# A change to a kernel

A Trainium2 kernel in raw Bass. Each change is traced through the code before it is run; then its result is given, and at the end why.

## The inputs

From the reference program:

~~~python
D_MODEL = 1024
BATCH = 1
SEQ = 512
DEPTH = 2
N_A = DEPTH // 2
N_B = DEPTH - N_A
PLE_DIM = 256
N_HEADS = 16
HEAD_DIM = 64
ROPE_DIM = 32
QK_DIM = HEAD_DIM + ROPE_DIM
Q_LORA = 384
KV_LORA = 256
MIX_WIDTH = N_HEADS * HEAD_DIM
MLA_IN = Q_LORA + KV_LORA + ROPE_DIM + MIX_WIDTH
SB_IN = 2 * MIX_WIDTH
ROPE_THETA = 10000.0
Q_BLOCK = 128
EPS = 1e-6
N_A_LAYERS = DEPTH // 2
N_B_LAYERS = DEPTH - N_A_LAYERS
CHUNK = 128
A_EXPAND = 2
A_WIDTH = A_EXPAND * D_MODEL
A_GROUPS = 16
A_GROUP_DIM = A_WIDTH // A_GROUPS
N_Q_HEADS = D_MODEL // HEAD_DIM
N_KV_HEADS = max(1, N_Q_HEADS // 8)
Q_PER_KV = N_Q_HEADS // N_KV_HEADS
B_WIDTH = N_Q_HEADS * HEAD_DIM
KV_WIDTH = N_KV_HEADS * HEAD_DIM
WINDOW = 128
EPS_2 = 1e-5
_drawn_inputs = setup_inputs
def setup_inputs(seed=0):
    out = dict(first_inputs(seed))
    for name, value in second_inputs(seed + 1).items():
        if name != "x":
            out[name + "_2"] = value
    return out
def setup_inputs(seed=0):
    import zlib
    import numpy as np
    out = dict(_drawn_inputs(seed))
    spreads = {}
    factors = {'mla_ln_g': 8.0,
     'mla_q_norm_g': 8.0,
     'mla_kv_norm_g': 8.0,
     'mla_q_head_g': 8.0,
     'mla_k_head_g': 8.0,
     'kv_ln_g': 8.0,
     'sb_ln_g': 8.0,
     'a_norm_g_2': 8.0,
     'a_ln_g_2': 31.36,
     'a_ln_b_2': 28.855,
     'a_bs_2': 8.0,
     'kv_norm_g_2': 23.258,
     'b_kv_2': 19.404,
     'b_norm_g_2': 21.512,
     'b_bq_2': 8.0,
     'b_sinks_2': 182.264,
     'final_norm_g_2': 20.359}
    for name, (base, spread) in spreads.items():
        noise = np.random.default_rng([zlib.crc32(name.encode()), seed]).standard_normal(out[name].shape)
        drawn = base * np.exp(spread * noise) if base else spread * noise
        out[name] = __import__('jax').numpy.asarray(drawn.astype(out[name].dtype))
    for name, factor in factors.items():
        out[name] = (out[name] * factor).astype(out[name].dtype)
    return out
~~~

## The kernel

This version passes the check below. Parts that the changes do not touch are left out, as marked.

~~~python
import numpy as np
from contextlib import ExitStack
import concourse.bass as bass
from concourse import mybir
F32 = mybir.dt.float32
F32R = mybir.dt.float32r
I32 = mybir.dt.int32
ALU = mybir.AluOpType
ACT = mybir.ActivationFunctionType
AX = mybir.AxisListType
P = 128
T = 512
MB = T // P
D = 1024
KD = D // P
HEADS = 16
PAIRS = HEADS // 2
HD = 64
# ... lines 19 to 54 left out
    at, cols = 0, {}
# ... lines 56 to 65 left out
class Chain:
# ... lines 67 to 76 left out
    def begin(self, i, first, per):
        self.n0, self.per, self.off = self.n, per, (i - first) * per
    def end(self, count):
        assert self.n - self.n0 == self.per, (self.n - self.n0, self.per)
        self.n, self.off = self.n0 + self.per * count, 0
# ... lines 82 to 85 left out
def build(nc, ctx, ins, out, cols):
    sems = {}
    def S(name):
        if name not in sems:
            sems[name] = ctx.enter_context(nc.semaphore(name))
        return sems[name]
    base = 16512
    at = [base]
# ... lines 94 to 105 left out
    sg = keep("sg", [P, KD, T])
# ... lines 107 to 115 left out
    ident_r = keep("ident_r", [P, P], F32R)
# ... lines 117 to 120 left out
    window_r = keep("window_r", [P, 2 * P], F32R)
# ... lines 122 to 130 left out
    def put(name, shape, kb, dt=F32, of=None):
        off = (R2 if of is None else of) + int(kb * 1024)
        assert of is not None or off + int(np.prod(shape[1:])) * 4 <= nc.sbuf_usable_end, name
        return nc.alloc_sbuf_tensor_at(name, shape, dt, offset=off)
    ps = [nc.alloc_psum_tensor(f"ps{b}", [P, T], F32) for b in range(8)]
# ... lines 136 to 143 left out
    q_tok = put("q_tok", [P, MB, HEADS * QK], 20)
    kv_tok = put("kv_tok", [P, MB, HEADS, 2 * HD], 44)
# ... lines 146 to 169 left out
    def head_rows(s, other=False):
        return slice(HD * (s ^ other), HD * (s ^ other) + HD)
# ... lines 172 to 177 left out
    wsT = put("wsT", [P, GROUPS, P], 64)
    ws_tok = put("ws_tok", [P, GROUPS, P], 72)
    bs_all = put("bs_all", [P, GROUPS, P], 72)
    v_ring = [put(f"v_ring{s}", [P, MB, P], 80 + 2 * s) for s in range(2)] + [put(f"v_ring{2 + s}", [P, MB, P], 2 * s, of=SGM) for s in range(2)]
    ln_g, ln_b = put("ln_g", [P, GW], 0, of=SG), put("ln_b", [P, GW], 8, of=SG)
    yh, yl = put("yh", [P, GROUPS, T], 32, F32R), put("yl", [P, GROUPS, T], 0, F32R)
# ... lines 184 to 194 stand in the diff
    cos2, sin2 = put("cos2", [P, MB, HD], 83), put("sin2", [P, MB, HD], 84)
    sink = put("sink", [P, HEADS], 85)
    out_tok = put("out_tok", [P, MB, D], 32)
    sm = [0]
    def little(*shape):
        n = int(np.prod(shape))
# ... lines 201 to 209 left out
    q_ss, k_ss = little(HEADS, MB), little(HEADS, MB)
# ... lines 211 to 216 left out
    minus_half = little(HEADS * MB)
# ... lines 218 to 226 left out
    first_item, n_items = {}, 0
    for name, n in (("h_mla", 8), ("latent", 5), ("o_mla", 8), ("p0", 2), ("x0", 8), ("h_kv", 8), ("h_sb", 8), ("o_sb", 8),
                    ("p1", 2), ("x1", 8), ("h_g", 8), ("y", 16), ("h_bq", 8), ("h_bkv", 8), ("o_b", 8)):
        first_item[name] = n_items
        n_items += n
    def items(name, a=0, b=99):
        return [first_item[name] + k for k in range(a, b)]
    def source(s):
        return sum(max(0, min(s + 1 - first_item[name], n))
                   for name, n in (("latent", 5), ("p0", 2), ("x0", 8), ("p1", 2), ("x1", 8), ("y", 16)))
    ROUND = {"h_mla": 0, "h_kv": 1, "h_sb": 1, "h_g": 2, "h_bkv": 3, "h_bq": 3}
    def item(s):
        name = [n for n in first_item if first_item[n] <= s][-1]
        return name, s - first_item[name]
# ... lines 241 to 245 left out
    LINEARS = [
        Linear("mla_cq", w_in, 8, columns(0, 672, 336), True, A0, items("h_mla")),
        Linear("mla_gate", w_in, 8, columns(672, 1696), False, A0, items("h_mla")),
        Linear("q_up", ins["mla_w_q_up"][0], 3, columns(0, HEADS * QK, 4 * QK), True, CQ[:3], IQ),
# ... lines 250 to 302 left out
    W_SCORES, W_PROBS, W_OUT, W_Q = (4, 6), 0, 2, 3
    @block.sync
    def _(sp_):
# ... lines 306 to 308 left out
        def load(r, i=None):
            L, k0, nk, c0, w = loads[r]
# ... lines 311 to 332 left out
    def _(pe):
# ... lines 334 to 337 left out
        def group(L, g, i=None, before={}):
            G = L.group0 + g
            for l, last in ((0, "o_read"), (1, "o2_read")):
                if G == lin[f"out{l}"].group0 + 1:
                    pe.wait_ge(S(last), HEADS)
                    pe.wait_ge(S("src_ready"), source(first_item[f"p{l}"] + 1))
            if G == lin["out1"].group0 + 1:
                pe.wait_ge(S("ws_ok"), 4)
            if G == lin["b_out"].group0 + 1:
                pe.wait_ge(S("ow_read"), HEADS)
# ... lines 348 to 352 left out
            if G >= 2:
                pe.wait_ge(S(group_read[G - 2][0]), group_read[G - 2][1] + (0 if i is None else 8 * i))
# ... lines 355 to 362 left out
            for k in range(L.kt):
                r = L.load0 + g * L.lpg + k // 2
                if k % 2 == 0:
                    pe.wait_ge(S("lo_ready"), (r + 1) + (0 if i is None else 2 * L.lpg * i))
                pe.wait_ge(S("act_lo"), L.items[k] + 1)
# ... lines 368 to 379 left out
        def linear(name, r=None, before={}, late={}):
            L = lin[name]
            if name in LOOPED:
                with pe.Fori(0, L.n // 2) as i:
                    for g in range(2):
                        group(L, g, i)
            else:
                for g in range(L.n):
                    group(L, g, before=late if g == L.n - 1 else {} if g else before if r is None else norm(r, L.group0))
# ... lines 389 to 434 left out
        def to_T(s, ring, sem, bank=7):
# ... lines 436 to 477 left out
        def mla_pair(i, first=False, last=False):
# ... lines 479 to 503 left out
        mla_pair(0, first=True)
# ... lines 505 to 507 left out
        def on_the_way(l):
# ... lines 509 to 515 left out
            def spatial_weights():
                pe.wait_ge(S("o2_read"), HEADS)
                pe.wait_ge(S("src_ready"), source(first_item["p1"] + 1))
# ... lines 519 to 526 left out
        pe.wait_ge(S("pT_a"), HEADS)
# ... lines 528 to 545 left out
        def sb_tails(h, s):
            for j in reversed(range(MB)):
# ... lines 548 to 550 left out
                for k in range(j, MB):
                    n = T - k * P
                    to = ps[3 * s + b][:, c + (k - j) * P:c + (k - j) * P + n]
# ... lines 554 to 576 left out
        def first_scores():
# ... lines 578 to 581 left out
        linear("sb_q", late={6: first_scores})
# ... lines 583 to 597 left out
        with pe.Fori(1, PAIRS - 1) as i:
            for s in range(2):
                sb_step(2 * i + s, s, i)
        for s in range(2):
            sb_step(HEADS - 2 + s, s, PAIRS - 1, scores=False)
        sb_values(HEADS - 1, 1, PAIRS - 1)
        linear("out1", before=on_the_way(1))
# ... lines 605 to 609 left out
        with pe.Fori(0, GROUPS // 4) as i:
            for s in range(4):
# ... lines 612 to 615 left out
                for c in range(MB):
                    t = pe.matmul(ps[4 + s][:, c * P:(c + 1) * P], v_ring[s][:, c, :], wsT[:, bass.ds(g, 1), :],
                                  start=c == 0, stop=c == MB - 1, skip_group_check=True)
# ... lines 619 to 623 left out
        G = lin["b_gate"].group0
        assert G % 2 == 1
        def keys_and_q():
            pe.wait_ge(S(group_read[G][0]), group_read[G][1])
            pe.wait_ge(S("kv_dup"), 4)
            for e in range(2):
                for m in range(MB):
                    t = pe.transpose(ps[W_SCORES[1] + e][:, m * P:(m + 1) * P], k_dup[:, m, e, :], ident)
# ... lines 632 to 651 stand in the diff
                bank, c = ps[W_PROBS + j // 2], (j % 2) * 256
                t = pe.transpose(bank[:, c:c + P], pw[s][:, j, P:2 * P], ident)
                if j < MB - 1:
                    t = pe.transpose(bank[:, c + P:c + 2 * P], pw[s][:, j + 1, 0:P], ident)
            t.then_inc(S("wT_done"), 1)
        def win_values(h, s, e, first=False):
            pe.wait_ge(S("pwT_ok"), h + 1)
            if not first:
                pe.wait_ge(S("ow_read"), h)
            for j in range(MB):
                n = min(256, T - j * P)
                t = pe.matmul(ps[W_OUT][:, j * P:j * P + n], v_dup[:, e, j, :], pwT[s][:, j, 0:n],
                              start=j == 0, stop=j == MB - 1, skip_group_check=True)
# ... lines 665 to 702 stand in the diff
            pe.wait_ge(S("fin_ready"), k + 1)
            if k % 4 == 0:
                G = lin["b_out"].group0 + k // 4
                pe.wait_ge(S(group_read[G][0]), group_read[G][1])
            if k == 5:
                for n, (sem, count, t) in enumerate((("acc_done", 7 * 4 + 6, acc), ("sq_done", 8 * 4 + 8, sq[1]))):
                    pe.wait_ge(S(sem), count)
                    for m in range(MB):
                        last = pe.matmul(result_bank(3, 1)[:, T - MB + m:T - MB + m + 1], t[:, m * P:(m + 1) * P], ones[:, 0:1],
                                         start=n == m == 0, stop=n == 1, skip_group_check=True)
                last.then_inc(S("norm_done"), 1)
                pe.wait_ge(S("nrm_in"), 5)
            for m in range(MB):
                t = pe.transpose(result_bank(m, k // 4)[:, (k % 4) * P:(k % 4 + 1) * P], sg[:, k, m * P:(m + 1) * P], ident)
            t.then_inc(S("fin_T"), 1)
    @block.scalar
    def _(act):
        link = Chain(act, S("act_chain"))
# ... lines 721 to 725 left out
        def split(r, i=None):
            if r >= len(loads):
                return
            L, k0, nk, c0, w = loads[r]
            turn = 0 if i is None else i
# ... lines 731 to 733 left out
            act.activation(w_hi[r % 2][:, 0:nk, 0:w], stage[r % 4][:, 0:nk, 0:w], ACT.Copy).then_inc(S("hi_ready"), 1)
        def hi(s):
            src, h, _ = parts(s)
            name, k = item(s)
            if name in ROUND:
                act.wait_ge(S("x_new"), 8 * ROUND[name] + k + 1)
                act.activation(h, xT[:, k, :], ACT.Identity, scale=gain(name, k)).then_inc(S("act_hi"), 1)
            else:
                act.wait_ge(S("src_ready"), source(s))
                act.activation(h, src, ACT.Copy).then_inc(S("act_hi"), 1)
        def used(name):
            act.wait_ge(S("ring_used"), end_load(name))
        def group_done(L, g, i=None):
            act.wait_ge(S("ring_used"), L.load0 + (g + 1) * L.lpg + (0 if i is None else i * 2 * L.lpg))
        def linear(name, read=None, extra=(), first=None, further=False, near=False):
            L, extra = lin[name], list(extra)
            def reads(g, banks, i=None):
                if read:
                    if L.load0 + (g + 1) * L.lpg < len(loads):
                        group_done(L, g, i)
                    for n in banks:
                        read(L, g if i is None else g + 2 * i, n, ps[4 * ((L.group0 + g) % 2) + n])
            def groups(count, i=None):
                for g in range(count):
                    for j in range(L.lpg):
                        split_to(L.load0 + g * L.lpg + j + 1, i)
                        if g and j < 2:
                            reads(g - 1, range(4) if L.lpg == 1 else range(2 * j, 2 * j + 2), i)
                        if extra:
                            extra.pop(0)()
                end = L.load0 + count * L.lpg
                split_to(end + (0 if near else 1), i)
                if first:
                    first()
                reads(count - 1, range(2), i)
                if further:
                    split_to(end + 2, i)
                reads(count - 1, range(2, 4), i)
            if name in LOOPED:
                n = 3 if further else 1 if near else 2
                split_to(L.load0 + n - 1)
                assert ahead[0] == L.load0 + n
                with act.Fori(0, L.n // 2) as i:
                    ahead[0] = L.load0 + n
                    groups(2, i)
                ahead[0] = end_load(name) + n
            else:
                groups(L.n)
            assert not extra
# ... lines 783 to 789 left out
        def silu_gate(L, g, n, bank):
            k = 4 * g + n
            act.wait_ge(S(L.read), k + 1)
            act.activation(sg[:, k, :], sg[:, k, :], ACT.Silu).then_inc(S("sg_ready"), 1)
        def copy_to(t):
            def read(L, g, n, bank):
                act.activation(chunk(t, 4 * g + n), bank[:, :], ACT.Copy).then_inc(S(L.read), 1)
            return read
        def normed_rows(t, r):
            def read(L, g, n, bank):
                if g == 0 and n == 0:
                    act.wait_ge(S("nrm_ok"), r + 1)
                act.activation(t[:, n, g * T:(g + 1) * T], bank[:, :], ACT.Identity, scale=nrm[:, n:n + 1]).then_inc(S(L.read), 1)
# ... lines 803 to 814 left out
        def the_masks():
            act.wait_ge(S("masks_in"), 16)
            m0 = cols["neg_tri"][0]
            for t, name in ((neg_tri_r, "neg_tri"), (causal_r, "causal"), (strict_r, "strict_t"), (window_r, "window")):
                a, b = cols[name]
                act.activation(t[:, :], masks[:, a - m0:b - m0], ACT.Copy).then_inc(S("masks_ok"), 1)
            act.wait_ge(S("cst_in"), 16)
            act.activation(ident_r[:, :], ident, ACT.Copy).then_inc(S("masks_ok"), 1)
        def nothing():
# ... lines 824 to 829 left out
        def latent_squares():
            act.wait_ge(S("mla_cq_read"), 8)
            for m in range(MB):
                for (a, b), to in (((0, Q_LORA), lat_ss[:, m:m + 1]), ((Q_LORA, Q_LORA + KV_LORA), lat_ss[:, MB + m:MB + m + 1]),
                                   ((Q_LORA + KV_LORA, 672), kr_ss[:, m, :])):
                    last = act.activation(lat_sq[:, m, a:b], proj[:, m, a:b], ACT.Square, accum_out=to)
            last.then_inc(S("lat_sq"), 1)
# ... lines 837 to 852 left out
        def kv_read(L, g, n, bank):
            act.activation(kv_tok[:, n, 4 * g:4 * g + 4, :], bank[:, :].rearrange("p (h d) -> p h d", h=4), ACT.Identity,
                           scale=lat_ss[:, MB + n:MB + n + 1]).then_inc(S(L.read), 1)
# ... lines 856 to 862 left out
        def head_T(h, s, sem, to, g, ok, bank=7):
# ... lines 864 to 866 left out
            act.activation(to[s][0:QK, :], ps[bank][0:QK, :], ACT.Identity, scale=gain(g, 0, QK)).then_inc(S(ok), 1)
# ... lines 868 to 871 left out
        def probs(h, s, first=False, between=None):
            if not first:
                act.wait_ge(S("pT_done"), h)
            for r, j in enumerate(reversed(range(MB))):
# ... lines 876 to 880 left out
                scale = q_ss[:, h, j:j + 1] if isinstance(h, int) else q_ss[:, bass.ds(h, 1), j]
                act.activation(pr[:, QRY_COL[j]:QRY_COL[j] + n], ps[b][:, c:c + n], ACT.Exp, bias=nb[:, j:j + 1],
                               scale=scale, accum_out=ssum[:, j:j + 1]).then_inc(S("exp_done"), 1)
        def probs_T(h, first=False):
# ... lines 885 to 887 left out
            act.activation(prT[:, 0:T], ps[3][:, :], ACT.Copy).then_inc(S("pT_a"), 1)
        def o_hi(pair, buf, sem, name):
            act.wait_ge(S(sem), 2 * pair + 2)
            act.activation(chunk(buf, pair), tmp[0][:, :], ACT.Copy).then_inc(S("act_hi"), 1)
        def mla_pair(i, first=False, last=False):
# ... lines 893 to 909 left out
        mla_pair(0, first=True)
# ... lines 911 to 947 left out
        def soft(h, s, first=False):
# ... lines 949 to 962 left out
        def weights(h, s, first=False):
# ... lines 964 to 969 left out
        def sb_values(i, first=False):
# ... lines 971 to 973 left out
            act.activation(v_pair2[:, :, :], vs, ACT.Copy).then_inc(S("v2_ok"), 1)
        def q_twice(pair, s, kq):
            q = qT_sb[head_rows(s), pair, :] if isinstance(pair, int) else qT_sb[head_rows(s), bass.ds(pair, 1), :]
            act.activation(kq[1][s][head_rows(s, True), :], q, ACT.Copy).then_inc(S("q_twice"), 1)
        def sb_pair(i, first=False, second_last=False, last=False):
# ... lines 979 to 993 left out
            if not last and not second_last:
# ... lines 995 to 998 left out
            if not last:
# ... lines 1000 to 1005 left out
        linear("sb_q", extra=[nothing] * 6 + [first_soft, lambda: soft(0, 0, first=True)], near=True)
        sb_pair(0, first=True)
        with act.Fori(1, PAIRS - 2) as i:
            link.begin(i, 1, 8)
            sb_pair(i)
        link.end(PAIRS - 3)
        sb_pair(PAIRS - 2, second_last=True)
        sb_pair(PAIRS - 1, last=True)
        o_hi(PAIRS - 1, a0h, "o2_read", "o_sb")
        rest_of_layer(1, 2, "h_g")
        def v_read(L, g, n, bank):
            if g == 0 and n == 0:
                act.wait_ge(S("nrm_ok"), 3)
            act.activation(v_g[:, 4 * g:4 * g + 4, n, :], bank[:, :].rearrange("p (g d) -> p g d", g=4), ACT.Identity,
                           scale=nrm[:, n:n + 1]).then_inc(S(L.read), 1)
        def g_silu(L, g, n, bank):
# ... lines 1022 to 1026 left out
            for m in (n - 1, n):
                act.wait_ge(S("src_ready"), 4 * g + (m + source(first_item["y"])))
                act.activation(chunk(yh, 4 * g + m), tmp[m % 2][:, :], ACT.Copy).then_inc(S("act_hi"), 1)
        linear("g_v", v_read)
        linear("g_u", near=True)
        act.wait_ge(S("v_done"), 2 * MB)
        with act.Fori(0, GROUPS // 4) as i:
            for s in range(4):
                g = 4 * i + s
                act.wait_ge(S("sv_free"), g + 1)
                act.activation(v_ring[s][:, :, :], v_g[:, bass.ds(g, 1), :, :], ACT.Copy).then_inc(S("vr_ok"), 1)
        act.preload_act_table_set("silu_and_others")
        linear("g_g", g_silu, further=True)
        def x_square(r, after=None):
            def read(L, g, n, bank):
                k = 4 * g + n
                if after:
                    hi(first_item[after] + k)
                square(r, k)
                if not after:
                    act.activation(sg[:, k, :], xT[:, k, :], ACT.Identity, scale=gain("final", k)).then_inc(S("fin_ready"), 1)
            return read
# ... lines 1049 to 1059 stand in the diff
                act.wait_ge(S("wT_done"), h - 1)
            for n in range(MB):
                a = P if n == 0 else 0
                c = (n % 2) * 256
                act.activation(pw[s][:, n, a:256], ps[W_SCORES[s] + n // 2][:, c + a:c + 256], ACT.Exp, bias=nb_w[s][:, n:n + 1],
                               accum_out=ssum_w[s][:, n:n + 1])
            act.activation(es_w[s], es_w[s], ACT.Exp).then_inc(S("wexp_done"), 1)
        def win_probs_T(h, s):
            act.wait_ge(S("wT_done"), h + 1)
            if not (isinstance(h, int) and h < 2):
                act.wait_ge(S("ow_done"), h - 1)
# ... lines 1071 to 1099 stand in the diff
        act.wait_ge(S("nrm_ok"), 5)
        for h in range(2):
            act.wait_ge(S("fin_T"), 4 * h + 4)
            for m in range(2):
                act.activation(out_tok[:, m, h * T:(h + 1) * T], result_bank(m, h)[:, :], ACT.Identity, scale=nrm[:, m:m + 1])\
                   .then_inc(S("out_act"), 1)
    @block.vector
    def _(dve):
        link = Chain(dve, S("dve_chain"))
# ... lines 1109 to 1113 left out
        def split(r, i=None):
            if r >= len(loads):
                return
            L, k0, nk, c0, w = loads[r]
            dve.wait_ge(S("hi_ready"), r + 1 + (0 if i is None else 8 * i))
            dve.tensor_tensor(w_lo[r % 2][:, 0:nk, 0:w], stage[r % 4][:, 0:nk, 0:w], w_hi[r % 2][:, 0:nk, 0:w], ALU.subtract)\
               .then_inc(S("lo_ready"), 1)
        def lo(s):
# ... lines 1122 to 1124 left out
            if name in ROUND:
                dve.scalar_tensor_tensor(l, xT[:, k, :], gain(name, k), h, ALU.mult, ALU.subtract).then_inc(S("act_lo"), 1)
            else:
                dve.tensor_tensor(l, src, h, ALU.subtract).then_inc(S("act_lo"), 1)
        def tmp_free(name, k):
            if first_item[name] + k >= 2:
                dve.wait_ge(S("act_lo"), first_item[name] + max(k - 1, 0))
        def group_done(L, g, i=None):
            dve.wait_ge(S("ring_used"), L.load0 + (g + 1) * L.lpg + (0 if i is None else i * 2 * L.lpg))
        def linear(name, read=None, extra=(), then=None, first=None, further=False, near=False):
            L, extra = lin[name], list(extra)
            def reads(g, banks, i=None):
                if read:
                    if L.load0 + (g + 1) * L.lpg < len(loads):
                        group_done(L, g, i)
                    at = g if i is None else g + 2 * i
                    for n in banks:
                        read(L, at, n, ps[4 * ((L.group0 + g) % 2) + n])
                        if then and n % 2:
                            then(at, n - 1)
            def groups(count, i=None):
                for g in range(count):
                    for j in range(L.lpg):
                        split_to(L.load0 + g * L.lpg + j + 1, i)
                        if g and j < 2:
                            reads(g - 1, range(4) if L.lpg == 1 else range(2 * j, 2 * j + 2), i)
                        if extra:
                            extra.pop(0)()
                end = L.load0 + count * L.lpg
                split_to(end + (0 if near else 1), i)
                if first:
                    first()
                reads(count - 1, range(2), i)
                if further:
                    split_to(end + 2, i)
                reads(count - 1, range(2, 4), i)
            if name in LOOPED:
                n = 3 if further else 1 if near else 2
                split_to(L.load0 + n - 1)
                assert ahead[0] == L.load0 + n
                with dve.Fori(0, L.n // 2) as i:
                    ahead[0] = L.load0 + n
                    groups(2, i)
                ahead[0] = end_load(name) + n
            else:
                groups(L.n)
            assert not extra
# ... lines 1172 to 1180 left out
        def mean_square(r, eps, sums):
            dve.wait_ge(S("norm_done"), r + 1)
            dve.tensor_scalar(nrm, sums, 1.0 / D, eps, ALU.mult, ALU.add).then_inc(S("nrm_in"), 1)
# ... lines 1184 to 1194 left out
        def nothing():
            pass
        def normed_to(t, r, scale=None):
            def read(L, g, n, bank):
                dve.wait_ge(S("rstd_ok"), r + 1)
                k = 4 * g + n
                to = t[n % 2][:, :] if isinstance(t, list) else chunk(t, k)
                if isinstance(t, list):
                    dve.wait_ge(S("sgm_free"), k + 1)
                if scale is None:
                    ins = dve.tensor_tensor(to, bank[:, :], rstd[:, :], ALU.mult)
                else:
                    ins = dve.scalar_tensor_tensor(to, bank[:, :], scale, rstd[:, :], ALU.mult, ALU.mult)
                ins.then_inc(S(L.read), 1)
            return read
# ... lines 1210 to 1262 left out
        def normed_rows(t, bias=None):
            def read(L, g, n, bank):
                w = L.groups[g][1]
                c = g * L.groups[0][1]
                to, src, by = t[:, n, c:c + w], bank[:, 0:w], nrm[:, n:n + 1]
# ... lines 1268 to 1279 left out
        def latent(k):
# ... lines 1281 to 1283 left out
            dve.tensor_scalar(tmp[s % 2][:, :], ps[lat_bank(k)][:, :], gain("latent", k), None, ALU.mult).then_inc(S("src_ready"), 1)
        linear("mla_gate", normed_to(sg, 0), [nothing, latent_mean] + [nothing] * 4
               + [lambda: stream("latent", 0, 3, latent), lambda: stream("latent", 3, 5, latent)])
        def head_sums(ss, n, name, later=()):
            def read(L, g, m, bank):
# ... lines 1289 to 1291 left out
                to = ss[:, 4 * g:4 * g + 4, :]
# ... lines 1293 to 1296 left out
                if name == "q":
                    dve.tensor_scalar(to, to, 1e-6 * QK, None, ALU.add).then_inc(S("q_ss_in"), 1)
                else:
                    link(dve.tensor_tensor(to, to, kr_ss.rearrange("p m o -> p o m").to_broadcast([P, 4, MB]), ALU.add))
                    dve.tensor_scalar(to, to, 1.0 / QK, 1e-6, ALU.mult, ALU.add).then_inc(S("k_ss_in"), 1)
# ... lines 1302 to 1306 left out
        def maxima(h):
            def scaled(j, n):
                link.wait(n)
                scale = q_ss[:, h, j:j + 1] if isinstance(h, int) else q_ss[:, bass.ds(h, 1), j]
                dve.scalar_tensor_tensor(nb[:, j:j + 1], mx[:, j:j + 1], -1.0, scale, ALU.mult, ALU.mult).then_inc(S("nb_done"), 1)
            last = None
            for r, j in enumerate(reversed(range(MB))):
# ... lines 1314 to 1318 left out
                last = (j, n)
            scaled(*last)
        def normalize(h):
            for r, j in enumerate(reversed(range(MB))):
# ... lines 1323 to 1325 left out
                dve.tensor_scalar(pr[:, at], pr[:, at], rsum[:, j:j + 1], None, ALU.mult).then_inc(S("p_ready"), 1)
        def probs_T(h, first=False):
# ... lines 1328 to 1332 left out
        def o_gate(h, s, pair, bank, done, read, name):
            dve.wait_ge(S(done), h + 1)
            dve.wait_ge(S("act_lo"), pair + first_item[name])
            rows = slice(HD * s, HD * s + HD)
            g = sg[rows, pair, :] if isinstance(pair, int) else sg[rows, bass.ds(pair, 1), :]
            dve.tensor_tensor(tmp[0][rows, :], bank[rows, :], g, ALU.mult).then_inc(S(read), 1)
        def o_lo(pair, h, l, name):
            dve.wait_ge(S("act_hi"), pair + (first_item[name] + 1))
            dve.tensor_tensor(chunk(l, pair), tmp[0][:, :], chunk(h, pair), ALU.subtract).then_inc(S("act_lo"), 1)
        def mla_pair(i, first=False):
# ... lines 1343 to 1357 left out
        mla_pair(0, first=True)
# ... lines 1359 to 1391 left out
        def rest_of_layer(l, r, after, meanwhile=nothing):
# ... lines 1393 to 1408 left out
        def soft(h, s, first=False):
            done = []
            for p, (parts_, a, b) in enumerate(PIECES):
# ... lines 1412 to 1418 left out
                dve.tensor_tensor(sp_l[:, a:b], sp[s][:, a:b], sp_h[:, a:b], ALU.subtract).then_inc(S("sp_done"), 1)
        def sb_pair(i, first=False, second=False):
# ... lines 1421 to 1431 left out
        sb_pair(0, first=True)
# ... lines 1433 to 1441 left out
        def spatial_weights():
            for q in range(4):
                dve.wait_ge(S("ws_T"), q + 1)
                dve.tensor_tensor(wsT[:, 4 * q:4 * q + 4, :], ps[4 + q][:, :].rearrange("p (g t) -> p g t", g=4),
                                  keep_t.rearrange("p (o t) -> p o t", o=1).to_broadcast([P, 4, P]), ALU.mult).then_inc(S("ws_ok"), 1)
# ... lines 1447 to 1459 left out
        def v_normed(m):
            def do():
                dve.wait_ge(S("bn_ok"), 1)
                dve.tensor_scalar(v_g[:, :, m, :], v_g[:, :, m, :], bn_mv[:, m, 0:1], bn_rs[:, m:m + 1], ALU.subtract, ALU.mult)\
                   .then_inc(S("v_n"), 1)
            return do
        def two_gated(g, n):
            ks = [4 * g + n, 4 * g + n + 1]
            for s, k in enumerate(ks):
                dve.wait_ge(S("gs_ready"), k + 1)
                dve.tensor_tensor(chunk(ug, k), chunk(ug, k), sgm[s][:, :], ALU.mult).then_inc(S("sgm_free"), 1)
            for s, k in enumerate(ks):
                dve.wait_ge(S("sgm_free"), k + 3)
                dve.wait_ge(S("act_lo"), k + (first_item["y"] - 1))
                dve.tensor_tensor(tmp[s][:, :], chunk(ug, k), v_g[:, k, :, :] if isinstance(k, int) else v_g[:, bass.ds(k, 1), :, :],
                                  ALU.mult).then_inc(S("src_ready"), 1)
            for s, k in enumerate(ks):
                dve.wait_ge(S("act_hi"), k + (first_item["y"] + 1))
                dve.tensor_tensor(chunk(yl, k), tmp[s][:, :], chunk(yh, k), ALU.subtract).then_inc(S("act_lo"), 1)
        linear("g_u", normed_to(ug, 2), [v_moments] + [v_normed(m) for m in range(MB)], near=True)
        dve.wait_ge(S("bs_in"), 16)
        with dve.Fori(0, GROUPS // 4) as i:
            for s in range(4):
                g = 4 * i + s
                dve.wait_ge(S("sv_free"), g + 5)
                bias = bs_all[:, bass.ds(g, 1), :].to_broadcast([P, MB, P])
                dve.tensor_tensor(v_g[:, bass.ds(g, 1), :, :], ps[4 + s][:, :].rearrange("p (c t) -> p c t", c=MB), bias, ALU.add)\
                   .then_inc(S("sv_read"), 1)
        dve.wait_ge(S("sv_read"), 4 + GROUPS)
        linear("g_g", normed_to(sgm, 2), then=two_gated, further=True)
        def add_x(r, after=None):
            def read(L, g, n, bank):
                k = 4 * g + n
                if not after and g:
                    dve.wait_ge(S("bank_done"), n + 1)
                dve.tensor_tensor(xT[:, k, :], xT[:, k, :], bank[:, :], ALU.add).then_inc(S("x_new"), 1)
                if after and k:
                    lo(first_item[after] + k - 1)
# ... lines 1498 to 1501 left out
        lo(first_item["h_bq"] + KD - 1)
        add_square(3, KD - 1)
        dve.wait_ge(S("rows2_in"), 32)
        linear("b_q", normed_rows(bq_tok, bq_all), [nothing, nothing, norm(3, 1e-5, "b_q")] + [lo_two("h_bkv", t) for t in range(4)])
        linear("b_kv", normed_rows(bkv_tok, bkv_all))
        def win_maxima(h, s):
            dve.wait_ge(S("w_done"), h + 1)
            dve.tensor_reduce(mx[:, 0:1], ps[W_SCORES[s]][:, P:256], AX.X, ALU.max)
            dve.tensor_reduce(mx[:, 1:2], ps[W_SCORES[s]][:, 256:512], AX.X, ALU.max)
            link(dve.tensor_reduce(mx[:, 2:4], ps[W_SCORES[s] + 1][:, :].rearrange("p (n c) -> p n c", n=2), AX.X, ALU.max))
            link(dve.tensor_scalar(nb_w[s], mx, (sink[:, h:h + 1] if isinstance(h, int) else sink[:, bass.ds(h, 1)]), -1.0, ALU.max, ALU.mult))
            dve.tensor_scalar(es_w[s], nb_w[s], (sink[:, h:h + 1] if isinstance(h, int) else sink[:, bass.ds(h, 1)]), None, ALU.add).then_inc(S("wnb_done"), 1)
        def win_normalize(h, s):
            dve.wait_ge(S("wexp_done"), h + 1)
            link(dve.tensor_tensor(ssum_w[s], ssum_w[s], es_w[s], ALU.add))
            link(dve.reciprocal(ssum_w[s], ssum_w[s]))
            for n in range(MB):
# ... lines 1519 to 1546 stand in the diff
        mean_square(4, 1e-5, result_bank(3, 1)[:, T - MB:T])
        for h in range(2):
            dve.wait_ge(S("fin_T"), 4 * h + 4)
            for m in (2, 3):
                dve.tensor_scalar(out_tok[:, m, h * T:(h + 1) * T], result_bank(m, h)[:, :], nrm[:, m:m + 1], None, ALU.mult)\
                   .then_inc(S("out_dve"), 1)
    @block.gpsimd
    def _(pool):
        link = Chain(pool, S("pool_chain"))
# ... lines 1556 to 1570 left out
        def chunk(t, k):
            return t[:, k, :] if isinstance(k, int) else t[:, bass.ds(k, 1), :]
        def rotate(to, src, w, s, add_sem):
            pool.tensor_tensor(to, src, rope[:, w, :, :], ALU.mult)
            pool.tensor_tensor(rope_b[s][:, :, 0:16], src[:, :, 16:32], rope[:, w + 1, :, 0:16], ALU.mult)
            link(pool.tensor_tensor(rope_b[s][:, :, 16:32], src[:, :, 0:16], rope[:, w + 1, :, 16:32], ALU.mult))
            pool.tensor_tensor(to, to, rope_b[s][:, :, :], ALU.add).then_inc(S(add_sem), 1)
# ... lines 1578 to 1589 left out
        def mla_head(h, s, first=False):
            if not first:
                pool.wait_ge(S("kT_done"), h - 1)
            one = isinstance(h, int)
            q = q_tok[:, :, h * QK:(h + 1) * QK] if one else q_tok[:, :, bass.ds(h * QK, QK)]
            k = kv_tok[:, :, h, 0:HD] if one else kv_tok[:, :, bass.ds(h, 1), 0:HD]
            r = k_ss[:, h, :] if one else k_ss[:, bass.ds(h, 1), :]
            r = r.rearrange("p (m o) -> p m o", o=1) if one else r.rearrange("p o m -> p m o")
            pool.tensor_copy(q_ring[s][:, :, 0:HD], q[:, :, 0:HD])
            rotate(q_ring[s][:, :, HD:QK], q[:, :, HD:QK], 0, s, "qk_ring")
            pool.tensor_tensor(k_ring[s][:, :, 0:HD], k, r.to_broadcast([P, MB, HD]), ALU.mult)
            pool.tensor_tensor(k_ring[s][:, :, HD:QK], rope[:, 4, :, :], r.to_broadcast([P, MB, ROPE]), ALU.mult)\
# ... lines 1602 to 1617 left out
        def kq_parts(pair, s, kq):
# ... lines 1619 to 1621 left out
            for t, h in ((kT_sh, kb), (qT_sb, qb)):
                last = pool.tensor_copy(h[head_rows(s), :], of_pair(t))
            link(last)
            for t, h, l in ((kT_sh, kb, kb[head_rows(s, True), :]), (qT_sb, qb, ql[head_rows(s), :])):
                for c in (T // 2, 0):
                    cs = slice(c, c + T // 2)
                    last = pool.tensor_tensor(l[:, cs], of_pair(t, cs), h[head_rows(s), cs], ALU.subtract)
            last.then_inc(S("kq_ok"), 1)
# ... lines 1630 to 1638 left out
        with pool.Fori(2, PAIRS) as i:
            link.begin(i, 2, 2)
# ... lines 1641 to 1643 left out
        link.end(PAIRS - 2)
        pool.wait_ge(S("kq_ok"), HEADS)
        pool.wait_ge(S("q_twice"), HEADS)
        pool.dma_start(ws_tok[:, :, :], ins["a_ws_2"][0].rearrange("g t s -> t g s")).then_inc(S("ws_in"), 16)
        pool.wait_ge(S("o2_read"), HEADS)
# ... lines 1649 to 1656 left out
        for m in range(MB):
            pool.wait_ge(S("v_n"), m + 1)
            v = v_g[:, :, m, :]
            pool.tensor_tensor(v, v, ln_g[:, :].rearrange("p (g d) -> p g d", g=GROUPS), ALU.mult).then_inc(S("v_done"), 1)
# ... lines 1661 to 1671 left out
        def rotate_pair(src):
            r = bqr[:, :, :].rearrange("p m (e d) -> p m e d", e=2)
            t = bq_t[:, :, :].rearrange("p m (e d) -> p m e d", e=2)
            def table(x, a, b):
                return x[:, :, a:b].unsqueeze(2).to_broadcast([P, MB, 2, b - a])
            pool.tensor_tensor(r, src, table(cos2, 0, HD), ALU.mult)
            pool.tensor_tensor(t[:, :, :, 0:32], src[:, :, :, 32:HD], table(sin2, 0, 32), ALU.mult)
            link(pool.tensor_tensor(t[:, :, :, 32:HD], src[:, :, :, 0:32], table(sin2, 32, HD), ALU.mult))
            return r, t
        pool.wait_ge(S("rot_in"), 32)
        pool.wait_ge(S("b_kv_read"), 4)
        r, t = rotate_pair(bkv_tok[:, :, 0:P].rearrange("p m (e d) -> p m e d", e=2))
        for half in range(2):
            pool.tensor_tensor(k_dup[:, :, :, half * HD:(half + 1) * HD], r, t, ALU.add).then_inc(S("kv_dup"), 1)
        for half in range(2):
            pool.tensor_copy(v_dup[:, :, :, half * HD:(half + 1) * HD].rearrange("p e m d -> p m e d"),
                             bkv_tok[:, :, P:KVW].rearrange("p m (e d) -> p m e d", e=2))\
                .then_inc(S("kv_dup"), 1)
# ... lines 1690 to 1714 stand in the diff
        "w_kv_2", "b_kv_2", "b_w_in_2", "b_bq_2", "b_sinks_2", "b_w_out_2"]
_GAINS = ["mla_ln_g", "kv_ln_g", "sb_ln_g", "a_norm_g_2", "kv_norm_g_2", "b_norm_g_2", "final_norm_g_2", "mla_q_norm_g", "mla_kv_norm_g"]
def kernel(**inputs):
    import concourse.bacc as bacc
    from concourse.bass_utils import run_bass_kernel_spmd
    nc = bacc.Bacc("TRN2", target_bir_lowering=False, num_devices=1)
# ... lines 1721 to 1723 left out
    for name in ("mla_q_head_g", "mla_k_head_g"):
        gains += [np.reshape(inputs[name], -1)[:HD], np.ones(P - HD, inputs[name].dtype)]
# ... lines 1726 to 1733 left out
~~~

## The check

Each version is built for the chip and then run in the instruction-level simulator with its race detector on. The run must end, and the outputs must be finite and agree with the reference within bounds. A version can fail by a data race, a semaphore race, a deadlock, NaN or inf, wrong values, a read of memory that it has not written, or a refusal by the build. The simulator fills memory that was never written with NaN and refuses most reads of bytes that still belong to an earlier tile. The race detector takes semaphore waits and drains, with what follows from them, as order. Queue order serves between TensorE's matmuls and transposes, except in the row-tile case below; on another engine it does not order a compute instruction's write after an earlier compute instruction's read, whatever the distance. It also counts as data races, when nothing orders them, two engines on one PSUM bank and 32-partition quadrant, reads included; two matmuls from different row tiles of one tiling mode into one bank and quadrant; and two Pool instructions in which different Q7 cores both read or both write the same 16 partitions, the cores being counted from each operand's start partition. A wait on an engine's compute instruction covers its earlier compute instructions. Most reads of SBUF or PSUM bytes last written under another tensor's name are refused, padding included.

## Change 1, to the kernel above

~~~diff
--- before.py
+++ after.py
@@ -184,11 +184,13 @@
     bq_tok = put("bq_tok", [P, MB, D], 32)
     bkv_tok = put("bkv_tok", [P, MB, KVW], 0)
     k_dup = put("k_dup", [P, MB, 2, 2 * HD], 4)
-    k2T = put("k2T", [P, 2, T], 64)
+    k_hl = [put(f"k_hl{s}", [P, 2, T], 48 + 4 * s, F32R) for s in range(2)]
+    k_hz = [put(f"k_hz{s}", [P, 2, T], 56 + 4 * s, F32R) for s in range(2)]
     v_dup = put("v_dup", [P, 2, MB, P], 8)
     bqr = put("bqr", [P, MB, P], 12)
     bq_t = put("bq_t", [P, MB, P], 14)
-    bqT = put("bqT", [P, T], 68)
+    q_hi = [[put(f"q_hi{b}{s}", [P, T], 64 + 4 * b + 2 * s, F32R) for s in range(2)] for b in range(2)]
+    q_lo = [put(f"q_lo{b}", [P, T], 72 + 2 * b, F32R) for b in range(2)]
     pw = [put(f"pw{s}", [P, MB, 256], 16 + 4 * s) for s in range(2)]
     pwT = [put(f"pwT{s}", [P, MB, 256], 24 + 4 * s) for s in range(2)]
     bkv_all, bq_all = put("bkv_all", [P, KVW], 82), put("bq_all", [P, D], 0, of=SGM)
@@ -632,20 +634,22 @@
                 t.then_inc(S("k2_T"), 1)
             win_q(0, W_SCORES[0] + 1)
         def first_scores():
-            pe.wait_ge(S("k2_ok"), 2)
-            pe.wait_ge(S("bqT_ok"), 1)
+            pe.wait_ge(S("k2_lo"), 4)
+            pe.wait_ge(S("k2_z"), 2)
             win_scores(0, 0, 0)
         def win_scores(h, s, e):
-            rows = slice(HD * s, HD * s + HD)
+            i = h // 2
+            pe.wait_ge(S("bq_dup"), i + 1)
+            pe.wait_ge(S("bq_lo"), i + 1)
             for n in range(MB):
                 bank, c = ps[W_SCORES[s] + n // 2], (n % 2) * 256
-                q = bqT[rows, n * P:(n + 1) * P]
-                if n == 0:
-                    pe.matmul(bank[:, P:2 * P], q, k2T[rows, e, 0:P], start=True, stop=False, skip_group_check=True)
-                    pe.matmul(bank[:, P:2 * P], ident_r[:, :], window_r[:, P:2 * P], start=False, stop=True, skip_group_check=True)
-                else:
-                    pe.matmul(bank[:, c:c + 256], q, k2T[rows, e, (n - 1) * P:(n + 1) * P], start=n == 2, stop=False, skip_group_check=True)
-                    t = pe.matmul(bank[:, c:c + 256], ident_r[:, :], window_r[:, :], start=False, stop=True, skip_group_check=True)
+                k0 = max(n - 1, 0) * P
+                c += P if n == 0 else 0
+                w = (n + 1) * P - k0
+                to, ks = bank[:, c:c + w], slice(k0, k0 + w)
+                pe.matmul(to, q_hi[i % 2][s][:, n * P:(n + 1) * P], k_hl[s][:, e, ks], start=n % 2 == 0, stop=False, skip_group_check=True)
+                pe.matmul(to, q_lo[i % 2][:, n * P:(n + 1) * P], k_hz[s][:, e, ks], start=False, stop=False, skip_group_check=True)
+                t = pe.matmul(to, ident_r[:, :], window_r[:, 2 * P - w:2 * P], start=False, stop=True, skip_group_check=True)
             t.then_inc(S("w_done"), 1)
         def win_probs_T(s):
             for j in range(MB):
@@ -665,38 +669,34 @@
             t.then_inc(S("ow_done"), 1)
         def win_q(i, bank=W_Q):
             pe.wait_ge(S("bq_ok"), i + 1)
-            if not (isinstance(i, int) and i == 0):
-                pe.wait_ge(S("bqT_ok"), i)
+            if i > 0:
+                pe.wait_ge(S("bq_hi"), i)
+                pe.wait_ge(S("bq_lo"), i)
             for m in range(MB):
                 t = pe.transpose(ps[bank][:, m * P:(m + 1) * P], bqr[:, m, :], ident)
             t.then_inc(S("bqT_done"), 1)
-        def win_step(h, s, i, before, after, q=True):
-            if after is not None:
-                if s == 0:
-                    pe.wait_ge(S("bqT_ok"), i + 2)
+        def win_step(h):
+            i, s = h // 2, h % 2
+            if s == 0 and i + 2 < PAIRS:
+                win_q(i + 2)
+            if h + 2 < HEADS:
                 pe.wait_ge(S("wexp_done"), h + 1)
-                win_scores(h + 2, s, after)
-                if s == 1 and q:
-                    win_q(i + 2)
-            if before is not None:
-                win_values(h - 1, 1 - s, before, first=isinstance(h, int) and h == 1)
-            if before is None:
+                win_scores(h + 2, s, (h + 2) // 8)
+            if h > 0:
+                win_values(h - 1, 1 - s, (h - 1) // 8, first=h == 1)
+            else:
                 pe.wait_ge(S(read), n)
+                pe.wait_ge(S("bq_hi"), 2)
+                pe.wait_ge(S("bq_lo"), 2)
             pe.wait_ge(S("pw_ok"), h + 1)
             win_probs_T(s)
-        linear("b_gate", late={4: keys_and_q, 6: first_scores})
+        linear("b_gate", late={4: keys_and_q, 7: first_scores})
         win_scores(1, 1, 0)
         read, n = group_read[G + 1]
         pe.wait_ge(S(read), n - 3)
         win_q(1, W_PROBS)
-        win_step(0, 0, 0, None, 0)
-        win_step(1, 1, 0, 0, 0)
-        with pe.Fori(1, 3) as i:
-            for s in range(2):
-                win_step(2 * i + s, s, i, 0, 0)
-        for i in range(3, PAIRS):
-            for s in range(2):
-                win_step(2 * i + s, s, i, (2 * i + s - 1) // 8, 1 if i < PAIRS - 1 else None, q=i < PAIRS - 2)
+        for h in range(HEADS):
+            win_step(h)
         pe.wait_ge(S("wexp_done"), HEADS)
         linear("b_out", before={1: lambda: win_values(HEADS - 1, 1, 1)})
         for k in range(KD):
@@ -1049,11 +1049,11 @@
         linear("g_out", x_square(3, "h_bq"), further=True)
         linear("b_q", None, [nothing] * 3 + [hi_two("h_bkv", t) for t in range(4)])
         linear("b_kv")
-        def win_q(i, first=False, bank=W_Q):
+        def win_q(i, bank=W_Q):
             act.wait_ge(S("bqT_done"), i + 1)
-            if not first:
-                act.wait_ge(S("w_done"), 2 * i)
-            act.activation(bqT[:, :], ps[bank][:, :], ACT.Copy, scale=HD ** -0.5).then_inc(S("bqT_ok"), 1)
+            if i > 1:
+                act.wait_ge(S("w_done"), 2 * i - 2)
+            act.activation(q_hi[i % 2][0][:, :], ps[bank][:, :], ACT.Copy, scale=HD ** -0.5).then_inc(S("bq_hi"), 1)
         def win_probs(h, s):
             act.wait_ge(S("wnb_done"), h + 1)
             if not (isinstance(h, int) and h < 2):
@@ -1071,29 +1071,27 @@
             flat = pwT[s][:, :, :].rearrange("p j c -> p (j c)")
             act.activation(flat[:, 0:T], ps[W_PROBS][:, :], ACT.Copy)
             act.activation(flat[:, T:T + 384], ps[W_PROBS + 1][:, 0:384], ACT.Copy).then_inc(S("pwT_ok"), 1)
-        def win_pair(i, first=False, second_last=False, last=False):
+        def win_pair(i):
             a, b = 2 * i, 2 * i + 1
             win_probs(b, 1)
+            if i + 2 < PAIRS:
+                win_q(i + 2)
             win_probs_T(a, 0)
-            if not first:
+            if i > 0:
                 o_hi(i - 1, a0h, "ow_read", "o_b")
-            if not last:
+            if i < PAIRS - 1:
                 win_probs(a + 2, 0)
-                if not second_last:
-                    win_q(i + 2)
             win_probs_T(b, 1)
         def keys_and_q():
             for e in range(2):
                 act.wait_ge(S("k2_T"), e + 1)
-                act.activation(k2T[:, e, :], ps[W_SCORES[1] + e][:, :], ACT.Copy).then_inc(S("k2_ok"), 1)
-            win_q(0, first=True, bank=W_SCORES[0] + 1)
+                for s in range(2):
+                    act.activation(k_hl[s][:, e, :], ps[W_SCORES[1] + e][:, :], ACT.Copy).then_inc(S("k2_hi"), 1)
+            win_q(0, bank=W_SCORES[0] + 1)
         linear("b_gate", silu_gate, [nothing] * 6 + [keys_and_q, lambda: win_probs(0, 0)], near=True, first=lambda: win_q(1, bank=W_PROBS))
         act.preload_act_table_set("exp_and_others")
-        win_pair(0, first=True)
-        with act.Fori(1, PAIRS - 2) as i:
+        for i in range(PAIRS):
             win_pair(i)
-        win_pair(PAIRS - 2, second_last=True)
-        win_pair(PAIRS - 1, last=True)
         split_to(lin["b_out"].load0 + 1)
         o_hi(PAIRS - 1, a0h, "ow_read", "o_b")
         linear("b_out", x_square(4))
@@ -1519,28 +1517,43 @@
                 a = P if n == 0 else 0
                 t = dve.tensor_scalar(pw[s][:, n, a:256], pw[s][:, n, a:256], ssum_w[s][:, n:n + 1], None, ALU.mult)
             t.then_inc(S("pw_ok"), 1)
-        def win_pair(i, first=False, last=False):
+        def keys_lo():
+            for e in range(2):
+                dve.wait_ge(S("k2_hi"), 2 * e + 2)
+                for s in range(2):
+                    rows = head_rows(s, True)
+                    dve.tensor_tensor(k_hl[s][rows, e, :], ps[W_SCORES[1] + e][rows, :], k_hl[1 - s][rows, e, :], ALU.subtract)\
+                       .then_inc(S("k2_lo"), 1)
+        def win_q_lo(i, bank=W_Q):
+            dve.wait_ge(S("bq_hi"), i + 1)
+            if i > 1:
+                dve.wait_ge(S("w_done"), 2 * i - 2)
+            dve.scalar_tensor_tensor(q_lo[i % 2][:, :], ps[bank][:, :], HD ** -0.5, q_hi[i % 2][0][:, :], ALU.mult, ALU.subtract)\
+               .then_inc(S("bq_lo"), 1)
+        def win_pair(i):
             a, b = 2 * i, 2 * i + 1
             win_normalize(a, 0)
-            if not last:
+            if i + 2 < PAIRS:
+                win_q_lo(i + 2)
+            if i < PAIRS - 1:
                 win_maxima(a + 2, 0)
-            if not first:
+            if i > 0:
                 o_gate(a - 1, 1, i - 1, ps[W_OUT], "ow_done", "ow_read", "o_b")
             win_normalize(b, 1)
-            if not last:
+            if i < PAIRS - 1:
                 win_maxima(b + 2, 1)
-            if first:
+            if i == 0:
                 dve.wait_ge(S("sg_ready"), 24)
             o_gate(a, 0, i, ps[W_OUT], "ow_done", "ow_read", "o_b")
+        def keys_and_q():
+            keys_lo()
+            win_q_lo(0, W_SCORES[0] + 1)
         dve.wait_ge(S("sink_in"), 16)
-        linear("b_gate", normed_to(sg, 3), [nothing] * 7 + [lambda: win_maxima(0, 0)], near=True)
+        linear("b_gate", normed_to(sg, 3), [nothing] * 6 + [keys_and_q, lambda: win_maxima(0, 0)], near=True)
+        win_q_lo(1, W_PROBS)
         win_maxima(1, 1)
-        win_pair(0, first=True)
-        with dve.Fori(1, PAIRS - 1) as i:
-            link.begin(i, 1, 8)
+        for i in range(PAIRS):
             win_pair(i)
-        link.end(PAIRS - 2)
-        win_pair(PAIRS - 1, last=True)
         split_to(lin["b_out"].load0 + 1)
         o_gate(HEADS - 1, 1, PAIRS - 1, ps[W_OUT], "ow_done", "ow_read", "o_b")
         linear("b_out", add_x(4))
@@ -1690,25 +1703,40 @@
         pool.wait_ge(S("kv_dup"), 4)
         pool.wait_ge(S("b_q_read"), 8)
         def win_rotate(i):
-            if not (isinstance(i, int) and i == 0):
+            if i > 0:
                 pool.wait_ge(S("bqT_done"), i)
-            r, t = rotate_pair((bq_tok[:, :, i * P:(i + 1) * P] if isinstance(i, int) else bq_tok[:, :, bass.ds(i * P, P)]).rearrange("p m (e d) -> p m e d", e=2))
+            r, t = rotate_pair(bq_tok[:, :, i * P:(i + 1) * P].rearrange("p m (e d) -> p m e d", e=2))
             pool.tensor_tensor(bqr[:, :, :], bqr[:, :, :], bq_t[:, :, :], ALU.add).then_inc(S("bq_ok"), 1)
+        def win_q_twice(i):
+            both = q_hi[i % 2]
+            pool.wait_ge(S("bq_hi"), i + 1)
+            if i > 1:
+                pool.wait_ge(S("w_done"), 2 * i - 2)
+            for s in range(2):
+                last = pool.tensor_copy(both[1][head_rows(s), :], both[0][head_rows(1), :])
+            pool.wait_ge(S("bq_lo"), i + 1)
+            link(last)
+            pool.tensor_copy(both[0][head_rows(1), :], both[0][head_rows(0), :]).then_inc(S("bq_dup"), 1)
         def win_o_lo(i):
             pool.wait_ge(S("act_hi"), i + (first_item["o_b"] + 1))
             pool.tensor_tensor(chunk(a0l, i), tmp[0][:, :], chunk(a0h, i), ALU.subtract).then_inc(S("act_lo"), 1)
+        for s in range(2):
+            zero = pool.memset(k_hz[s][head_rows(s, True), :, :].bitcast(F32), 0.0)
         win_rotate(0)
-        with pool.Fori(1, 3) as i:
-            link.begin(i, 1, 1)
-            win_rotate(i)
-        link.end(2)
-        with pool.Fori(3, PAIRS) as i:
-            link.begin(i, 3, 1)
-            win_rotate(i)
-            win_o_lo(i - 3)
-        link.end(PAIRS - 3)
-        for i in range(PAIRS - 3, PAIRS):
-            win_o_lo(i)
+        for s in range(2):
+            pool.wait_ge(S("k2_hi"), 4)
+            pool.tensor_copy(k_hz[s][head_rows(s), :, :], k_hl[s][head_rows(s), :, :]).then_inc(S("k2_z"), 1)
+        for i in range(2):
+            win_q_twice(i)
+            win_rotate(i + 1)
+        for i in range(PAIRS):
+            if i > 0:
+                win_o_lo(i - 1)
+            if i + 2 < PAIRS:
+                win_q_twice(i + 2)
+            if i + 3 < PAIRS:
+                win_rotate(i + 3)
+        win_o_lo(PAIRS - 1)
         root(nrm, MB, "nrm_in", 5, "nrm_ok")
 _INS = ["x", "p", "positions", "mla_w_in", "mla_w_q_up", "mla_w_kv_up", "mla_q_head_g", "mla_k_head_g", "mla_w_out", "w_kv_shared",
         "sb_w_in", "sb_w_out", "ple_w_proj", "ple_w_gate", "a_w_in_2", "a_ln_g_2", "a_ln_b_2", "a_ws_2", "a_bs_2", "a_w_out_2",
~~~

### Trace

1. The hunks in order.
- Allocations: `k2T` and `bqT` go. New float32r tensors are `k_hl[s]` (KiB 48, 52), `k_hz[s]` (56, 60), `q_hi[b][s]` (64 to 72) and `q_lo[b]` (72, 74).
- PE `first_scores`, `win_scores`: three full-height matmuls per block; waits on `k2_lo`, `k2_z`, `bq_dup`, `bq_lo`.
- PE `win_q`, `win_step`: unrolled; `win_q(i + 2)` moves ahead of the scores; `first_scores` moves to slot 7.
- ACT `win_q`: writes `q_hi[i % 2][0]`, increments `bq_hi`.
- ACT `win_pair`, `keys_and_q`: unrolled; two key copies per `e`, on `k2_hi`.
- DVE: new `keys_lo` and `win_q_lo`, reading banks 6, 7, 5, 0, 3.
- Pool: memsets and copies into `k_hz`, new `win_q_twice`, loops unrolled.

2. Space. The `k` tensors are 2·512·4 = 4096 bytes each and the `q` tensors 2048 each, so they tile KiB 48 to 76 without overlap. `bq_tok` takes 4·1024·4 = 16 KiB at 32 to 48, and `bkv_all` starts at 82. KiB 48 to 64 previously held the upper half of `yh`. Pool's memsets follow `pool.wait_ge(S("b_q_read"), 8)`, which comes after PE's `g_out` reads of `yh` in PE order. `out_tok` at 32 to 48 does not reach the new tensors.

3. Operand legality. Pool has no PSUM operand in the new lines. Each DVE instruction has one PSUM input and one SBUF input, and in `keys_lo` both start at the same partition. `pool.tensor_copy(both[0][head_rows(1), :], both[0][head_rows(0), :])` shifts partitions on Pool, which no printed Pool line of the passing code plainly does; the Trainium skill does not say whether the build accepts it. Whether the builder accepts a memset through `.bitcast(F32)` as the producer of a float32r operand is likewise not stated. The verdict does not rest on either point.

4. Arithmetic. Both halves of bank `6 + e` hold the same key, since `k_dup` duplicates it. ACT writes hi to all 128 rows of `k_hl[0]` and `k_hl[1]`. DVE with s = 0 overwrites `k_hl[0]` rows 64:128 with lo, reading `k_hl[1]` rows 64:128, which stay hi. With s = 1 it writes `k_hl[1]` rows 0:64 from `k_hl[0]` rows 0:64. `q_hi[b][s]` ends with head s on both halves, so the first matmul gives qh·kh + qh·kl. The second gives ql·kh, the other head's rows meeting the zeros of `k_hz[s]`. Windows: n = 0 has c = 128, w = 128, mask columns 128:256; n = 1 has c = 256, k0 = 0, w = 256; n = 3 has k0 = 256, c = 256. `start` is set at n = 0 and 2, once per bank, and the later block uses disjoint columns. The values come out right.

5. Counts. `k2_hi` reaches 4, `k2_lo` 4, `k2_z` 2; `bq_hi`, `bq_lo`, `bq_dup`, `bq_ok` and `bqT_done` reach 8 each (indices 0, 1, then i + 2 up to 7). Each has one incrementing engine, so a wait names a definite instruction. Pool rotates 0, 1, 2, then i + 3 up to 7. The removed `link.begin`/`link.end` calls served only the `Fori` counting.

6. Can the unrolled order deadlock? At h = 0, PE `win_q(2)` needs `bq_ok` 3, and Pool's rotate 2 follows `win_q_twice(1)`, needing `bq_hi` 2 and `bq_lo` 2. Those come from ACT's `first` lambda and DVE's `win_q_lo(1)`, both after PE's `win_q(1)`, issued earlier. In a middle trip, h = 2 (i = 1): `win_q(3)` needs rotate 3, which follows `win_q_twice(2)` (`w_done` 2, `bq_hi` 3, `bq_lo` 3), all from pair 0. `win_scores(4)` needs `bq_dup` 3, from the same call. Pool's `win_o_lo(0)` needs ACT's `o_hi(0)` in pair 1, which needs `ow_read` 2 from DVE pair 1 and PE step 2. PE step 4 needs rotate 4, after that. At the last trips, h = 10 issues `win_q(7)` and h = 14, 15 issue no scores. The steady loop holds no cycle. Where slots 4 and 7 of `late` fire lies in left-out lines.

7. PSUM readers. ACT reads bank 6 for e = 0, and DVE reads it only after `k2_hi` 2; bank 7 after 4. For the q bank DVE waits on `bq_hi` i + 1, and PE refills it only after `bq_hi` i and `bq_lo` i. Bank 5 is rewritten by `win_scores(0)` after `bq_lo` 1, banks 6 and 7 after `k2_lo` 4, and bank 0 by `win_probs_T` after `bq_hi` 2 and `bq_lo` 2. These lines order the banks.

8. Reuse of `q_hi[b][0]`. ACT's write for i waits on `w_done` 2i − 2, the scores of pair i − 2, which waited on `bq_dup` and `bq_lo` of i − 2. Pool's overwrite of rows 64:128 follows DVE's read through `pool.wait_ge(S("bq_lo"), i + 1)` and Pool's own reads through `link(last)`, taking `link` to increment and wait as its other uses suggest; its body is left out.

9. Neighbours on Pool: the two copies in `win_q_twice`.
`last = pool.tensor_copy(both[1][head_rows(s), :], both[0][head_rows(1), :])` for s = 0, 1.
Are they ordered against each other? No wait stands between them; `link(last)` comes after both. Both read `both[0]` partitions 64:128. Counted from the operand's start partition, that input starts at 64 in both, so core 0 reads 64:80, core 1 reads 80:96, and so on, in each instruction: the same cores read the same partitions. The writes go to partitions 0:64 and 64:128, which are disjoint. By the stated counting this pair is clean.

10. The same rule across different start partitions. `pool.memset(k_hz[0][64:128])` and `pool.memset(k_hz[1][0:64])` write disjoint partitions. The second memset writes partitions 0:64 with cores 0 to 3, as the full-height `rotate_pair` writes do. The first starts at 64, so core 0 writes 64:80. The next instructions, after only `win_rotate(0)`'s lack of any wait (`if i > 0` skips it), are `pool.tensor_tensor(r, src, table(cos2, 0, HD), ALU.mult)`, writing all 128 partitions from 0, where core 4 writes 64:80. Two Pool instructions thus have different cores writing the same 16 partitions with nothing between them: `zero` is assigned and never linked, and the earlier waits on `kv_dup` and `b_q_read` precede the memsets. The check's rule is stated by partitions, not bytes, so this pair counts as a race. The passing `kq_parts` also uses half-height operands, but its surrounding waits are partly left out and close nothing here.

11. A second instance. `pool.tensor_copy(both[0][head_rows(1), :], both[0][head_rows(0), :])` writes 64:128 counted from 64, and `win_rotate(i + 1)` follows after a wait on `bqT_done` only, a PE count that does not cover this copy. Its writes from partition 0 put core 4 on 64:80. The Trainium skill's "GPSIMD Engine Reference" states that consecutive Pool instructions are no barrier between cores. The `k_hz[1]` copy, reading and writing 64:128, likewise follows rotate 0's final add with only a `k2_hi` wait.

12. Weighing. Values, counts, space and PSUM order close. Missing waits between half-height and full-height Pool instructions (steps 10 and 11) are present on every schedule, the memset pair coming first. A pass remains possible if the detector applies the rule only to shared bytes, and a build refusal from step 3 is a lesser possibility. The forecast is a data race on the Pool queue.

Verdict before the run: it fails with a data race (chance of passing: 36 in 100).

### Result

The version failed with a data race.

~~~text
RaceCondition: Serialization hazard (Pool instruction with Q7 core 0 writing SBUF partitions 64-79 then Pool instruction with Q7 core 4 writing SBUF partitions 64-79): the earlier instruction is Pool instruction #267 and engine Pool is only synchronized with Pool instructions through #266 when the current instruction issues; two Q7 cores both reading, or both writing, the same 16 SBUF partitions at the same time can corrupt data and hang the Pool engine (seen on trn2 hardware). Make the Pool engine wait for the earlier instruction's completion before it issues the current one.
Earlier instruction:
I-11643 :  PL Memset wait:S[b_q_read]>=8 out=[dt.float32@k_hz0_151_set+65536:[[1024, 64], [1, 1024]]] mode=Const constant=0 
Current instruction:
I-11645 :  PL TensorTensor out=[dt.float32@bqr_154_set:[[512, 128], [1, 512]]] in=[dt.float32@bq_tok_146_set:[[4096, 128], [1024, 4], [1, 128]], dt.float32@cos2_168_set:[[256, 128], [64, 4], [0, 2], [1, 64]]] op=AluOpType.mult 
~~~

## Trying a fix

Step 10 found this fault: #267 is the `k_hz0` memset and the current instruction writes `bqr`. Step 11 names the copies into `k_hz[1]` and before `win_rotate`. `win_o_lo(i)` before `win_q_twice(i + 3)` has the same gap. Each of these gaps needs a Pool completion wait or an explicit drain.

~~~diff
--- before.py
+++ after.py
@@ -1718,12 +1718,16 @@
             link(last)
             pool.tensor_copy(both[0][head_rows(1), :], both[0][head_rows(0), :]).then_inc(S("bq_dup"), 1)
+            pool.wait_ge(S("bq_dup"), i + 1)
         def win_o_lo(i):
             pool.wait_ge(S("act_hi"), i + (first_item["o_b"] + 1))
             pool.tensor_tensor(chunk(a0l, i), tmp[0][:, :], chunk(a0h, i), ALU.subtract).then_inc(S("act_lo"), 1)
+            pool.wait_ge(S("act_lo"), i + (first_item["o_b"] + 1))
         for s in range(2):
             zero = pool.memset(k_hz[s][head_rows(s, True), :, :].bitcast(F32), 0.0)
+        link(zero)
         win_rotate(0)
         for s in range(2):
             pool.wait_ge(S("k2_hi"), 4)
+            pool.wait_ge(S("bq_ok"), 1)
             pool.tensor_copy(k_hz[s][head_rows(s), :, :], k_hl[s][head_rows(s), :, :]).then_inc(S("k2_z"), 1)
         for i in range(2):
~~~

Every passage between full-height Pool work and copies starting at partition 64 now has a completion wait; later `win_q_twice` calls also inherit `win_rotate` order through `bq_ok`, `bqT_done` and `bq_hi`. The added waits name increments already issued by Pool, so they add no cycle, and no space changes. The left-out body of `link`, the slot handling of `late` and a hidden ordering fault remain risks, but the printed counts and PSUM order close, so a pass is likely. Chance of passing: 82 in 100.

The patched version passed the check.

The pass shows that with the four added orders together the version ends with right values and no reported race; no hunk was run alone, and the patched version was not run on a chip. The patch cures the fault and keeps the split operands. "increments already issued by Pool" is loose for `act_lo`, whose count also includes DVE's. The waits after `win_o_lo(5)` to `win_o_lo(7)` separate only full-height work, so this fault does not need them.

## Why change 1 failed

The rule comes from the check and the message: cores are counted from each operand's start partition, and two different cores may not both read or both write the same 16 partitions unordered, even in different tensors. In the passing kernel the same rotate followed `pool.wait_ge(S("kv_dup"), 4)` with no half-height write between, and its neighbours in the window loops started at partition 0.

The message reports corruption and hangs on trn2.

The trace in hindsight. Step 10 decided it.

Step 3 is false in "which no printed Pool line of the passing code plainly does": `kq_parts` writes `kb[head_rows(s, True), :]` from `h[head_rows(s), cs]`. Its build doubts are settled, since the version built and the patched version keeps both the bitcast memset and the shifting copy. Step 12's doubt about shared bytes is settled too: `k_hz0` and `bqr` share none.

Step 8 guessed at `link`, and step 6 rested on left-out `late` slots; the pass agrees with both. The trace missed a likely further pair, full-height `win_o_lo` before `win_q_twice`. The patched version orders it with an `act_lo` wait, and the pairs of step 11 with waits on `bq_dup` and `bq_ok`; none of these was run alone.

To carry over. When a change puts Pool compute instructions whose operands start at different partitions near each other, count the Q7 cores from each operand's start. Where different cores would both read or both write the same 16 partitions, even in different tensors, check that the later instruction is ordered after the earlier one's completion, by a wait or a chain of waits that covers it, or by an explicit drain.
